# A change to a kernel

A Trainium2 kernel in Tile. Each change is traced through the code before it is run; then its result is given, and at the end why.

## The inputs

From the reference program:

~~~python
D_MODEL = 1024
BATCH = 1
SEQ = 256
DEPTH = 2
GRID_W = 64
CTX_LEN = 256
EPS = 1e-6
ROPE_BASE = 10000.0
SSM_HEADS = 16
SSM_HEAD_DIM = 64
SSM_INNER = SSM_HEADS * SSM_HEAD_DIM
SSM_GROUPS = 2
SSM_STATE = 128
SSM_CONV = 5
SSM_CHUNK = 128
SSM_CONV_DIM = SSM_INNER + 2 * SSM_GROUPS * SSM_STATE
SWA_Q_HEADS = 8
SWA_KV_HEADS = 2
SWA_HEAD_DIM = 128
SWA_WINDOW = 128
SWA_BLOCK = 128
MLA_HEADS = 8
MLA_Q_RANK = 384
MLA_KV_RANK = 256
MLA_NOPE = 128
MLA_ROPE = 64
MLA_QK = MLA_NOPE + MLA_ROPE
MLA_V = 128
MLA_Q_BLOCK = 128
N_BRANCH = 3
FFN_HIDDEN = -(-8 * D_MODEL // (3 * 256)) * 256
IN_WIDTHS = (
    SSM_CONV_DIM,
    2 * SSM_HEADS,
    SWA_KV_HEADS * SWA_HEAD_DIM,
    SWA_KV_HEADS * SWA_HEAD_DIM,
    MLA_KV_RANK,
    MLA_ROPE,
    SSM_INNER,
    SWA_Q_HEADS * SWA_HEAD_DIM,
    MLA_Q_RANK,
    N_BRANCH * D_MODEL,
)
N_KV_SPLITS = 6
KV_COLS = sum(IN_WIDTHS[:N_KV_SPLITS])
IN_COLS = sum(IN_WIDTHS)
kernel_name = 'hybrid_ssd_swa_mla_dit_block'
~~~

The reference program's inputs, by name, type and shape:

~~~text
x: float32 [1, 256, 1024]
c: float32 [1, 1024]
ctx: float32 [1, 256, 1024]
c_ctx: float32 [1024]
w_mod: float32 [2, 1024, 6144]
b_mod: float32 [2, 6144]
norm1_g: float32 [2, 1024]
norm2_g: float32 [2, 1024]
w_in: float32 [2, 1024, 7904]
ssm_conv_w: float32 [2, 5, 1536]
ssm_conv_b: float32 [2, 1536]
ssm_dt_bias: float32 [2, 2, 16]
ssm_a_log: float32 [2, 2, 16]
ssm_d: float32 [2, 16]
ssm_norm_g: float32 [2, 1024]
swa_q_norm_g: float32 [2, 128]
swa_k_norm_g: float32 [2, 128]
swa_sink: float32 [2, 8]
mla_q_lat_g: float32 [2, 384]
mla_kv_lat_g: float32 [2, 256]
w_mla_uq: float32 [2, 384, 1536]
w_mla_ukv: float32 [2, 256, 2048]
mla_q_norm_g: float32 [2, 192]
mla_k_norm_g: float32 [2, 192]
w_p_ssm: float32 [2, 1024, 1024]
w_p_swa: float32 [2, 1024, 1024]
w_p_mla: float32 [2, 1024, 1024]
w_out: float32 [2, 1024, 1024]
w_ffn_in: float32 [2, 1024, 5632]
w_ffn_out: float32 [2, 2816, 1024]
~~~

## The kernel

This version passes the check below. Parts that the changes do not touch are left out, as marked.

~~~python
# ... lines 1 to 5 stand in the diff
from concourse import mybir
F32 = mybir.dt.float32
F32R = mybir.dt.float32r
BF16 = mybir.dt.bfloat16
AF = mybir.ActivationFunctionType
ALU = mybir.AluOpType
AX = mybir.AxisListType
PSUM = bass.MemoryType.PSUM
DRAM = bass.MemoryType.DRAM
P = 128
D = 1024
KT = 8
SEQ = 256
CTX = 256
DEPTH = 2
# ... lines 21 to 25 left out
NEG = -1.0e30
# ... lines 27 to 33 stand in the diff
        self.n = 0
        self.c = es.enter_context(tc.tile_pool(name="const", bufs=1))
        self.lp = es.enter_context(tc.tile_pool(name="layer", bufs=1))
        self.sm = es.enter_context(tc.tile_pool(name="small", bufs=3))
# ... lines 38 to 43 stand in the diff
        return f"{s}_{self.n}"
    def U(self, dt=F32, name="u"):
        return self.u.tile([P, 512], dt, tag="u", name=self.nm(name))
    def S(self, shape, tag, dt=F32, bufs=None):
        return self.sm.tile(list(shape), dt, tag=tag, name=self.nm(tag), bufs=bufs)
    def PS(self, tag):
        return self.pp.tile([P, 512], F32, tag=tag, name=self.nm(tag), bufs={"mm": 4, "s": 2, "t": 2}[tag])
    def wraw(self, src, n):
        raw = self.w.tile([P, WB], F32, tag="raw", name=self.nm("raw"), bufs=3)
        self.nc.sync.dma_start(raw[:, :n], src)
        return raw
    def wsplit(self, src, n):
        nc = self.nc
        raw = self.wraw(src, n)
        hi = self.w.tile([P, WB], F32R, tag="hi", name=self.nm("hi"))
# ... lines 59 to 63 left out
        mm = self.nc.tensor.matmul
        mm(out, a[0], b[0], start=start, stop=False)
        mm(out, a[0], b[1], start=False, stop=False)
        mm(out, a[1], b[0], start=False, stop=stop)
    def hilo(self, hi, lo, src, scale=None):
        nc = self.nc
        if scale is None:
            nc.scalar.activation(hi, src, AF.Copy)
            nc.vector.tensor_tensor(lo, src, hi.bitcast(F32), ALU.subtract)
        else:
            nc.scalar.activation(hi, src, AF.Identity, scale=scale)
            nc.vector.scalar_tensor_tensor(lo, src, scale, hi.bitcast(F32), ALU.mult, ALU.subtract)
    def rsqrt(self, out, v):
        self.nc.gpsimd.tensor_tensor(out, v, self.mhalf[:, 0 : v.free_size()], ALU.pow)
    def setup(self):
# ... lines 79 to 89 left out
        self.g2 = load("g2", [P, DEPTH, KT])
# ... lines 91 to 99 left out
        th = self.S([P, KT, 2], "cth")
        self.cs = c.tile([P, KT, 2], F32, name="cs")
# ... lines 102 to 120 stand in the diff
            nc.vector.tensor_scalar(gm, o, 1.0, None, ALU.add)
# ... lines 122 to 128 stand in the diff
        hs = []
        for k in range(KT):
# ... lines 131 to 144 stand in the diff
            v = self.S([P, 2], "nv")
            nc.vector.tensor_scalar(v, st[:, 0:2], 1.0 / D, EPS, ALU.mult, ALU.add)
            rs = self.S([P, 2], "nrs")
            self.rsqrt(rs, v)
            dg = self.U(name="ndg")[:, 0:256]
            for j in range(2):
                nc.vector.tensor_scalar(dg[:, j * P : (j + 1) * P], self.ident, rs[:, j : j + 1], None, ALU.mult)
            bc = self.PS("t")
            nc.tensor.matmul(bc[:, 0:256], self.ones, dg, start=True, stop=True)
            for k in range(KT):
                t = self.U(name="nt")[:, 0:256]
                nc.vector.scalar_tensor_tensor(t, x(k, s), gm[:, k, s : s + 1], bc[:, 0:256], ALU.mult, ALU.mult)
                hi, lo = hs[k][0][:, c], hs[k][1][:, c]
# ... lines 158 to 163 stand in the diff
        hi, lo = self.wsplit(src, 1024)
        for k in range(KT):
            w = slice(k * P, (k + 1) * P)
            self.mm3(ps[:, :n], (hi[:, w], lo[:, w]), (act[k][0][:, cols], act[k][1][:, cols]), k == 0, k == KT - 1)
        return ps[:, :n]
    def lin_b(self, blocks, act, n, tts):
        pss = {tt: self.PS("mm") for tt in tts}
        k0, tot = 0, sum(b[1] for b in blocks)
        for src, nk in blocks:
            hi, lo = self.wsplit(src, nk * n)
            for tt in tts:
                for k in range(nk):
                    a = act[k0 + k]
                    c = slice(tt * P, (tt + 1) * P)
                    w = slice(k * n, (k + 1) * n)
# ... lines 179 to 184 stand in the diff
        def load(name, shape):
            t = lp.tile(list(shape), F32, tag="p_" + name, name=self.nm("p_" + name))
# ... lines 187 to 189 left out
        for name, shape in (("convw", [P, 12, 5]), ("convb", [P, 12]), ("rowp", [P, 32 + 32 + 16 + 8]),
                            ("ssm_ng", [P, KT]), ("gswa", [P, 2]), ("gmla", [P, 2]), ("glat", [P, 5])):
# ... lines 192 to 209 left out
        for i in range(2):
# ... lines 211 to 214 left out
            for key, src, w, g in (("rs", ropes, P, gr[:, i * P : (i + 1) * P]), ("rm", ropem, 64, g)):
# ... lines 216 to 222 left out
                p[key].append(t)
    def rope(self, out, x, tab, tt, nh, w, tmp):
# ... lines 225 to 230 left out
        for b in range(2):
            for a in range(2):
                o = slice(a * 2 * f + b * f, a * 2 * f + b * f + f)
                i = slice(a * 2 * f + (1 - b) * f, a * 2 * f + (1 - b) * f + f)
# ... lines 235 to 243 stand in the diff
            ps = self.PS("s")
            score(ps, nk)
            rmax = self.S([P, 1], "rmax", bufs=4)
            nc.vector.tensor_reduce(rmax, ps[:, :nk], AX.X, ALU.max)
            nm = self.S([P, 1], "nm", bufs=4)
            if sink is None:
                nc.vector.tensor_scalar(nm, rmax, -scale, None, ALU.mult)
            else:
                nc.vector.tensor_scalar(nm, rmax, -scale, sink[1], ALU.mult, ALU.min)
            pt = self.U(name="prob")
            den = self.S([P, 1], "den", bufs=4)
            nc.scalar.activation(pt[:, :nk], ps[:, :nk], AF.Exp, bias=nm, scale=scale, accum_out=den)
            if sink is not None:
                es = self.S([P, 1], "esink", bufs=4)
                nc.scalar.activation(es, nm, AF.Exp, bias=sink[0])
# ... lines 259 to 264 stand in the diff
            s = col // 2
            if s not in groups:
                groups[s] = (kts, [(self.U(F32R, "pth"), self.U(F32R, "ptl")) for _ in range(len(kts) // 2)])
# ... lines 268 to 273 stand in the diff
                self.mm3(O[:, s * 256 : s * 256 + 256], vt(k), (pts[i // 2][0][:, c], pts[i // 2][1][:, c]),
                         i == 0, i == len(kts) - 1)
        n = 256 * len(groups)
        self.hilo(yhi[:, :n], ylo[:, :n], O[:, :n])
    def ssm_inproj(self, l, h):
        nc, d, p = self.nc, self.d, self.p
        tts = range(4)
        lat = self.lat = self.lp.tile([P, 4, 320], F32, tag="lat", name=self.nm("lat"))
# ... lines 282 to 288 stand in the diff
            nc.scalar.activation(lat[:, tt, :], ps[:, 0:320], AF.Copy)
            nc.scalar.activation(sq[:, 0:256], ps[:, 0:256], AF.Square, accum_out=ssl[:, tt : tt + 1])
            nc.scalar.activation(sq[:, 256:320], ps[:, 256:320], AF.Square, accum_out=ssl[:, 4 + tt : 5 + tt])
        nc.vector.tensor_scalar(ssl[:, 0:4], ssl[:, 0:4], 1.0 / 256, EPS, ALU.mult, ALU.add)
        nc.vector.tensor_scalar(ssl[:, 4:8], ssl[:, 4:8], 1.0 / 64, EPS, ALU.mult, ALU.add)
        rsl = self.S([P, 8], "rsl", bufs=1)
        self.rsqrt(rsl, ssl)
        for tt in tts:
            nc.vector.tensor_scalar(lat[:, tt, 0:256], lat[:, tt, 0:256], rsl[:, tt : tt + 1], None, ALU.mult)
            nc.vector.tensor_scalar(lat[:, tt, 256:320], lat[:, tt, 256:320], rsl[:, 4 + tt : 5 + tt], None, ALU.mult)
# ... lines 299 to 302 left out
        nc.scalar.activation(e, e, AF.Exp, scale=-1.0)
# ... lines 304 to 316 left out
        ps = self.PS("t")
# ... lines 318 to 335 left out
        ps = self.PS("t")
# ... lines 337 to 340 left out
    def conv_tile(self, l, h, m, cols):
        nc, p = self.nc, self.p
        n = cols.stop - cols.start
        ns = n // 256
        ps = self.lin_a(self.d["w_xbc"][l, m], h, cols)
        pad = self.S([P, 2, 260], "cpad", bufs=2)
        nc.gpsimd.memset(pad[:, 0:ns, 0:2], 0.0)
        nc.gpsimd.memset(pad[:, 0:ns, 258:260], 0.0)
        nc.scalar.activation(pad[:, 0:ns, 2:258], ps.rearrange("p (s t) -> p s t", s=ns), AF.Copy)
        v = self.U(name="cv")
        v3 = v[:, :n].rearrange("p (s t) -> p s t", s=ns)
        w = p["convw"]
        nc.vector.tensor_scalar(v3, pad[:, 0:ns, 0:256], w[:, m, 0:1], p["convb"][:, m : m + 1], ALU.mult, ALU.add)
        for j in range(1, 5):
            nc.vector.scalar_tensor_tensor(v3, pad[:, 0:ns, j : j + 256], w[:, m, j : j + 1], v3, ALU.mult, ALU.add)
        th = self.U(name="cth")
# ... lines 357 to 368 stand in the diff
                for g in range(2):
                    o = (j * 2 + g) * P
                    nc.tensor.transpose(ps[:, o : o + P], self.bT[g][:, (2 * i + j) * P : (2 * i + j + 1) * P], self.ident)
# ... lines 372 to 380 stand in the diff
                    nc.tensor.transpose(ps[:, i * P : (i + 1) * P], vs[i][:, tt * P : (tt + 1) * P], self.ident)
                t = self.U(name="xs")
                nc.scalar.activation(t, ps, AF.Copy)
                self.xs[tt, g] = t
    def zproj(self, l, h, tts):
# ... lines 386 to 398 stand in the diff
            return ap.unsqueeze(2).to_broadcast([P, 8, 64])
        v8 = lambda t: t.rearrange("p (h w) -> p h w", h=8)
        bt = lambda tt: self.btok[tt // 2][:, (tt % 2) * 256 + g * P : (tt % 2) * 256 + g * P + P]
        def state(tt, dr, prev):
            xd = self.U(name="xd")
            nc.gpsimd.tensor_tensor(v8(xd), v8(self.xs[tt, g]), b64(self.wd[:, tt, dr, hs]), ALU.mult)
            ps = self.PS("s")
            nc.tensor.matmul(ps, bt(tt), xd, start=True, stop=True)
            hn = self.U(name="hst")
            if prev is None:
                nc.scalar.activation(hn, ps, AF.Copy)
# ... lines 410 to 416 left out
        hin[0, 0] = state(3, 0, hin[0, 3])
# ... lines 418 to 423 stand in the diff
            nc.tensor.matmul(ps[:, 0:P], self.bT[g][:, tc_], self.cTt[g][:, tc_], start=True, stop=True)
            cb = self.S([P, 2, P], "cb", bufs=2)
# ... lines 426 to 428 left out
            xs = self.xs[tt, g]
            nc.gpsimd.tensor_tensor(v8(xf), v8(xs), b64(self.dt[:, tt, 0, hs]), ALU.mult)
            nc.gpsimd.tensor_tensor(v8(xb), v8(xs), b64(self.dt[:, tt, 1, hs]), ALU.mult)
            yd = self.PS("s")
            for q in range(2):
                e = [self.U(name="ef"), self.U(name="eb")]
                for dr in range(2):
                    r0 = tt * 32 + dr * 16 + 8 * g + 4 * q
                    nc.scalar.dma_start(e[dr].rearrange("p (h i) -> p h i", h=4),
                                        self.scr[r0 : r0 + 4, :].partition_broadcast(P))
# ... lines 439 to 447 left out
                nc.vector.tensor_tensor(e3(e[1]), e3(e[0]), cb[:, 1].unsqueeze(1).to_broadcast([P, 4, P]), ALU.mult)
# ... lines 449 to 454 stand in the diff
            nc.vector.tensor_tensor(xs, xs, yd, ALU.add)
            for dr in range(2):
                if (dr, tt) in hin:
                    ps = self.PS("t")
                    nc.tensor.matmul(ps, self.cTt[g][:, tc_], hin[dr, tt], start=True, stop=True)
# ... lines 460 to 474 stand in the diff
        nc.vector.tensor_scalar(v[:, :n], v[:, :n], 1.0 / D, 4 * EPS, ALU.mult, ALU.add)
        rs = self.S([P, 4], "ssr", bufs=1)
        self.rsqrt(rs[:, :n], v[:, :n])
        for tt in tts:
            for g in range(2):
                nc.vector.tensor_scalar(self.z[tt, g], self.z[tt, g], rs[:, tt : tt + 1], None, ALU.mult)
        ys = []
        for m in range(KT):
            ps = self.PS("t")
            for tt in tts:
                nc.tensor.transpose(ps[:, tt * P : (tt + 1) * P], self.z[tt, m // 4][:, (m % 4) * P : (m % 4 + 1) * P], self.ident)
            yh, yl = self.U(F32R, "yh"), self.U(F32R, "yl")
            self.hilo(yh[:, : n * P], yl[:, : n * P], ps[:, : n * P], scale=p["ssm_ng"][:, m : m + 1])
            ys.append((yh, yl))
# ... lines 489 to 495 stand in the diff
        ss = self.S([P, 4, 2], "ssk", bufs=1)
        for tt in range(4):
            o = slice((tt % 2) * 256, (tt % 2) * 256 + 256)
            nc.scalar.activation(kr[tt // 2][:, o], pss[tt][:, 0:256], AF.Copy)
            sq = self.U(name="sq")
            for j in range(2):
                nc.scalar.activation(sq[:, 0:P], pss[tt][:, j * P : (j + 1) * P], AF.Square, accum_out=ss[:, tt, j : j + 1])
            self.hilo(vh[tt // 2][:, o], vl[tt // 2][:, o], pss[tt][:, 256:512])
        v = ss.rearrange("p a b -> p (a b)")
        nc.vector.tensor_scalar(v, v, 1.0 / P, EPS, ALU.mult, ALU.add)
        rs = self.S([P, 4, 2], "rsk", bufs=1)
        self.rsqrt(rs.rearrange("p a b -> p (a b)"), v)
        for i in range(2):
            x = kr[i].rearrange("p (a w) -> p a w", a=4)
            nc.vector.tensor_tensor(x, x, rs[:, 2 * i : 2 * i + 2].rearrange("p a b -> p (a b)").unsqueeze(2).to_broadcast([P, 4, P]), ALU.mult)
        ro = self.U(name="ro")
        tmp = self.U(name="rt")
        for tt in range(2):
            o = slice(tt * 256, tt * 256 + 256)
            w3 = lambda t: t[:, o].rearrange("p (h w) -> p h w", h=2)
            self.rope(w3(ro), w3(kr[0]), p["rs"][1], tt, 2, P, w3(tmp))
        self.kT = []
        for g in range(2):
            ps = self.PS("t")
            for tt in range(4):
                src = (ro if tt < 2 else kr[1])[:, (tt % 2) * 256 + g * P : (tt % 2) * 256 + g * P + P]
                nc.tensor.transpose(ps[:, tt * P : (tt + 1) * P], src, self.ident)
            kh, kl = self.U(F32R, "kTh"), self.U(F32R, "kTl")
            self.hilo(kh[:, 0:256], kl[:, 0:256], ps[:, 0:256])
# ... lines 525 to 534 stand in the diff
            qr[tt] = self.U(name="qraw")
            nc.scalar.activation(qr[tt], pss[tt], AF.Copy)
            sq = self.U(name="sq")
            nc.scalar.activation(sq, pss[tt], AF.Square)
            nc.vector.tensor_reduce(ss[:, tt, :], sq.rearrange("p (h w) -> p h w", h=4), AX.X, ALU.add)
        nt = len(tts) * 4
        v = ss.rearrange("p a b -> p (a b)")[:, :nt]
        nc.vector.tensor_scalar(v, v, 1.0 / P, EPS, ALU.mult, ALU.add)
        rs = self.S([P, 4, 4], "rsq", bufs=1)
        self.rsqrt(rs.rearrange("p a b -> p (a b)")[:, :nt], v)
        v4 = lambda t: t.rearrange("p (h w) -> p h w", h=4)
        for tt in tts:
# ... lines 547 to 552 left out
        for i in range(4):
            ps = self.PS("t")
# ... lines 555 to 557 left out
            self.hilo(qh[:, 0:256], ql[:, 0:256], ps[:, 0:256])
            if n == 512:
                self.hilo(qh[:, 256:512], ql[:, 256:512], ps[:, 256:512], scale=p["gswa"][:, 0:1])
            qT.append((qh, ql))
        vh, vl = self.vs
        kh, kl = self.kT[g]
# ... lines 564 to 570 stand in the diff
                def f(ps, nk):
                    k0 = 0 if tt < 2 else 256
                    a = (qT[i][0][:, c], qT[i][1][:, c])
                    self.mm3(ps[:, :nk], a, (kh[:, k0 : k0 + nk], kl[:, k0 : k0 + nk]), True, tt >= 2)
                    if tt < 2:
                        o = slice((1 - tt) * P, (1 - tt) * P + P)
                        nc.tensor.matmul(ps[:, o], self.identb, self.maskb[:, tt, :], start=False, stop=True)
# ... lines 578 to 587 stand in the diff
        for j in range(2):
            ps = self.PS("t")
            for tt in range(4):
                nc.tensor.transpose(ps[:, tt * P : (tt + 1) * P], self.lat[:, tt, j * P : (j + 1) * P], self.ident)
            a, b = self.U(F32R, "ckh"), self.U(F32R, "ckl")
            self.hilo(a, b, ps, scale=p["glat"][:, 3 + j : 4 + j])
            self.ckT.append((a, b))
        kro, tmp = self.U(name="kro"), self.U(name="rt")
        for tt in range(4):
            o = slice(tt * P, tt * P + 64)
            w3 = lambda t: t.unsqueeze(1)
            self.rope(w3(kro[:, o]), w3(self.lat[:, tt, 256:320]), p["rm"][1] if tt < 2 else p["gkr"][1], tt, 1, 64, w3(tmp[:, o]))
            nc.vector.tensor_copy(kro[:, tt * P + 64 : tt * P + P], kro[:, o])
        ps = self.PS("t")
        for tt in range(4):
            nc.tensor.transpose(ps[:, tt * P : (tt + 1) * P], kro[:, tt * P : (tt + 1) * P], self.ident)
# ... lines 604 to 610 stand in the diff
            cq[tt] = self.U(name="cq")
            nc.scalar.activation(cq[tt][:, 0:384], pss[tt][:, 0:384], AF.Copy)
            sq = self.U(name="sq")
            nc.scalar.activation(sq[:, 0:384], pss[tt][:, 0:384], AF.Square, accum_out=ss[:, tt : tt + 1])
        n = len(tts)
        nc.vector.tensor_scalar(ss[:, :n], ss[:, :n], 1.0 / 384, EPS, ALU.mult, ALU.add)
        rs = self.S([P, 4], "rscq", bufs=1)
        self.rsqrt(rs[:, :n], ss[:, :n])
        for tt in tts:
            nc.vector.tensor_scalar(cq[tt][:, 0:384], cq[tt][:, 0:384], rs[:, tt : tt + 1], None, ALU.mult)
        self.cqT = []
        for j in range(3):
            ps = self.PS("t")
            for tt in tts:
                nc.tensor.transpose(ps[:, tt * P : (tt + 1) * P], cq[tt][:, j * P : (j + 1) * P], self.ident)
# ... lines 626 to 635 stand in the diff
        ss = self.S([P, 4, 2], "ssk", bufs=1)
        for tt in range(4):
            o = slice((tt % 2) * 256, (tt % 2) * 256 + 256)
            pv = pss[tt].rearrange("p (h c w) -> p h c w", h=2, c=2)
            o3 = lambda t: t[:, o].rearrange("p (h w) -> p h w", h=2)
            nc.scalar.activation(o3(kr[tt // 2]), pv[:, :, 0, :], AF.Copy)
            sq = self.U(name="sq")
            for j in range(2):
                nc.scalar.activation(sq[:, 0:P], pv[:, j, 0, :], AF.Square, accum_out=ss[:, tt, j : j + 1])
            self.hilo(o3(vh[tt // 2]), o3(vl[tt // 2]), pv[:, :, 1, :])
        v = ss.rearrange("p a b -> p (a b)")
        nc.vector.tensor_scalar(v, v, 1.0 / P, EPS, ALU.mult, ALU.add)
        rs = self.S([P, 4, 2], "rsk", bufs=1)
# ... lines 649 to 653 left out
        for j in range(2):
            ps = self.PS("t")
            for tt in range(4):
                nc.tensor.transpose(ps[:, tt * P : (tt + 1) * P],
                                    kr[tt // 2][:, (tt % 2) * 256 + j * P : (tt % 2) * 256 + j * P + P], self.ident)
# ... lines 659 to 665 stand in the diff
            qr[tt] = self.U(name="qraw")
            nc.scalar.activation(qr[tt][:, 0:384], pss[tt][:, 0:384], AF.Copy)
            sq = self.U(name="sq")
            nc.scalar.activation(sq[:, 0:384], pss[tt][:, 0:384], AF.Square)
            nc.vector.tensor_reduce(ss[:, tt, 0:2], sq[:, 0:256].rearrange("p (h w) -> p h w", h=2), AX.X, ALU.add)
            nc.vector.tensor_reduce(ss[:, tt, 2:4], sq[:, 256:384].rearrange("p (h w) -> p h w", h=2), AX.X, ALU.add)
        nt = len(tts)
        nc.vector.tensor_scalar(ss[:, :nt, 0:2], ss[:, :nt, 0:2], 1.0 / P, EPS, ALU.mult, ALU.add)
        nc.vector.tensor_scalar(ss[:, :nt, 2:4], ss[:, :nt, 2:4], 1.0 / 64, EPS, ALU.mult, ALU.add)
        rs = self.S([P, 4, 4], "rsq", bufs=1)
        self.rsqrt(rs.rearrange("p a b -> p (a b)")[:, : 4 * nt], ss.rearrange("p a b -> p (a b)")[:, : 4 * nt])
        rot = {}
        for tt in tts:
# ... lines 679 to 689 left out
        for j in range(2):
            ps = self.PS("t")
# ... lines 692 to 694 left out
            self.hilo(a[:, :n], b[:, :n], ps[:, :n], scale=p["gmla"][:, 0:1])
            qT.append((a, b))
            ps = self.PS("t")
            for tt in tts:
                nc.tensor.transpose(ps[:, tt * P : (tt + 1) * P], rot[tt][:, j].rearrange("p c w -> p (c w)"), self.ident)
            a = self.U(F32R, "qR")
# ... lines 701 to 707 stand in the diff
            def vt(k):
                o = slice((k % 2) * 256 + j * P, (k % 2) * 256 + j * P + P)
                return vh[k // 2][:, o], vl[k // 2][:, o]
            def score(tt):
                c = slice(tt * P, (tt + 1) * P)
                def f(ps, nk):
                    k0 = 0 if tt < 2 else 256
                    ks = slice(k0, k0 + nk)
                    self.mm3(ps[:, :nk], (qT[j][0][:, c], qT[j][1][:, c]), (kh[:, ks], kl[:, ks]), True, False)
                    nc.tensor.matmul(ps[:, :nk], qR[j][:, c], rh[:, ks], start=False, stop=False)
# ... lines 718 to 735 stand in the diff
        for m in range(KT):
            ps = self.lin_a(self.d["w_p"][l, b, m], ys, cols)
            t = gates[m][:, :n]
            nc.vector.scalar_tensor_tensor(t, t, 1.0, ps, ALU.add, ALU.mult)
# ... lines 740 to 750 stand in the diff
            t = self.U(name="x")
# ... lines 752 to 790 stand in the diff
            self.hilo(a[:, :n], b[:, :n], merged[m][:, :n])
# ... lines 792 to 801 stand in the diff
            t = self.U(name="fg")
            nc.scalar.activation(t[:, :n], ps, AF.Tanh, scale=0.5)
            nc.vector.scalar_tensor_tensor(t[:, :n], t[:, :n], 1.0, ps, ALU.add, ALU.mult)
            ps = self.lin_a(d["w_fi"][l, 2 * i + 1], h, cols)
            nc.vector.tensor_tensor(t[:, :n], t[:, :n], ps, ALU.mult)
# ... lines 807 to 819 stand in the diff
            for nk in (8, 8, 6):
                hi, lo = self.wsplit(d["w_fo"][l, m][:, k0 * P : (k0 + nk) * P], nk * P)
                for k in range(nk):
                    w = slice(k * P, (k + 1) * P)
# ... lines 824 to 838 stand in the diff
    with ExitStack() as es:
        Kern(tc, nc, d, es).run()
def pack(i):
    f = np.float32
    L = DEPTH
    ca = np.ascontiguousarray
    o = {}
    def part(v, *lead):
        return ca(np.moveaxis(v.reshape(*lead, -1, P), -1, -2))
    def wa(w):
        n, k, m = w.shape
        return ca(w.reshape(n, k // P, P, m // P, P).transpose(0, 3, 2, 1, 4)).reshape(n, m // P, P, -1)
    def wb(w, nk):
        n, k, m = w.shape
        return ca(w.reshape(n, k // (P * nk), nk, P, m).transpose(0, 1, 3, 2, 4)).reshape(n, k // (P * nk), P, nk * m)
# ... lines 854 to 860 stand in the diff
    w = i["w_in"]
    cuts = np.cumsum([0, 1536, 32, 256, 256, 256, 64, 1024, 1024, 384, 3072])
    xbc, dt, k, v, ckv, kr, z, q, cq, gt = [w[:, :, cuts[j] : cuts[j + 1]] for j in range(10)]
    o["w_xbc"] = wa(xbc)
    o["w_ckd"] = wb(np.concatenate([ckv, kr, dt], axis=-1), 2)
    o["w_kv"] = wb(np.concatenate([k, v], axis=-1), 2)
    o["w_q"] = np.stack([wb(q[:, :, g * 512 : g * 512 + 512], 2) for g in range(2)], axis=1)
    o["w_z"] = np.stack([wb(z[:, :, g * 512 : g * 512 + 512], 2) for g in range(2)], axis=1)
    o["w_cq"] = wb(cq, 2)
    o["w_g"] = wa(gt)
    uq = i["w_mla_uq"].reshape(L, 384, 4, 2, 192)
# ... lines 872 to 896 left out
        return np.stack([c, c], axis=2).reshape(SEQ, w), np.stack([-s, s], axis=2).reshape(SEQ, w)
# ... lines 898 to 917 left out
~~~

## The check

Each version is built for the chip and then run in the instruction-level simulator with its race detector on. The run must end, and the outputs must be finite and agree with the reference within bounds. A version can fail by a data race, a semaphore race, a deadlock, NaN or inf, wrong values, a read of memory that it has not written, or a refusal by the build. The simulator fills memory that was never written with NaN and refuses most reads of bytes that still belong to an earlier tile. Tile gives a tile its slot at its first write; tiles of one tag take their slots in the order in which the code first writes them, while other ready work may be reordered; a deadlock over slots is found when the kernel is built. The race detector takes semaphore waits and drains, with what follows from them, as order. Queue order serves between TensorE's matmuls and transposes, except in the row-tile case below; on another engine it does not order a compute instruction's write after an earlier compute instruction's read, whatever the distance. It also counts as data races, when nothing orders them, two engines on one PSUM bank and 32-partition quadrant, reads included; two matmuls from different row tiles of one tiling mode into one bank and quadrant; and two Pool instructions in which different Q7 cores both read or both write the same 16 partitions, the cores being counted from each operand's start partition. A wait on an engine's compute instruction covers its earlier compute instructions. Most reads of SBUF or PSUM bytes last written under another tensor's name are refused, padding included.

## Change 1, to the kernel above

~~~diff
--- before.py
+++ after.py
@@ -1,5 +1,6 @@
 import math
 from contextlib import ExitStack
+from itertools import chain
 import numpy as np
 import concourse.bass as bass
 import concourse.tile as tile
@@ -27,7 +28,20 @@
 SWA_SCALE = 128 ** -0.5
 MLA_SCALE = 192 ** -0.5
 WB = 1024
-NU = 74
+NU = 67
+def weave(main, fill):
+    acc = 0.0
+    while True:
+        try:
+            acc += next(main) or 0
+        except StopIteration as e:
+            return e.value
+        while acc >= 1:
+            acc -= 1
+            next(fill, None)
+def drain(gen):
+    for _ in gen:
+        pass
 class Kern:
     def __init__(self, tc, nc, d, es):
         self.tc, self.nc, self.d, self.es = tc, nc, d, es
@@ -38,6 +52,7 @@
         self.w = es.enter_context(tc.tile_pool(name="wts", bufs=2))
         self.u = es.enter_context(tc.tile_pool(name="units", bufs=NU))
         self.pp = es.enter_context(tc.tile_pool(name="psum", bufs=4, space=PSUM))
+        self.nacc = es.enter_context(tc.tile_pool(name="nacc", bufs=1))
         self.dr = es.enter_context(tc.tile_pool(name="scr", bufs=1, space=DRAM))
     def nm(self, s):
         self.n += 1
@@ -102,19 +117,42 @@
         nc.scalar.activation(th, self.cT, AF.Tanh, scale=0.5)
         nc.vector.scalar_tensor_tensor(self.cs, th, 1.0, self.cT, ALU.add, ALU.mult)
         nc.vector.tensor_scalar(self.cs, self.cs, 0.5, None, ALU.mult)
+        self.crow = c.tile([P, 2, D], F32, name="crow")
+        nc.scalar.dma_start(self.crow, d["crow"].partition_broadcast(P))
+        self.junk = c.tile([P, D], BF16, name="junk")
+        for s in range(2):
+            th = self.w.tile([P, WB], F32, tag="raw", name=self.nm("raw"), bufs=3)
+            nc.scalar.activation(th, self.crow[:, s, :], AF.Tanh, scale=0.5)
+            nc.vector.scalar_tensor_tensor(th, th, 1.0, self.crow[:, s, :], ALU.add, ALU.mult)
+            nc.vector.tensor_scalar(self.crow[:, s, :], th, 0.5, None, ALU.mult)
         self.mod = [c.tile([P, 48, 2], F32, name=f"mod{l}") for l in range(DEPTH)]
         self.gm = [[c.tile([P, KT, 2], F32, name=f"gm{l}{i}") for i in range(2)] for l in range(DEPTH)]
-    def modulation(self, l, ch):
+    def mod_pe(self, l, ch):
         nc = self.nc
         ps = self.PS("t")
         for m in range(8):
-            raw = self.wraw(self.d["w_mod"][l, ch * 8 + m], 1024)
+            raw = self.wraw(self.d["w_mod0"][m], 1024)
             for k in range(KT):
                 nc.tensor.matmul(ps[:, 2 * m : 2 * m + 2], raw[:, k * P : (k + 1) * P], self.cs[:, k, :],
                                  start=(k == 0), stop=(k == KT - 1))
         o = self.mod[l][:, ch * 8 : ch * 8 + 8, :]
+        nc.vector.tensor_copy(o, ps[:, 0:16].rearrange("p (m s) -> p m s", s=2))
+        self.mod_end(l, ch)
+    def mod_dve(self, l, ch):
+        nc = self.nc
+        for m in range(8):
+            raw = self.wraw(self.d["w_modT"][l, ch * 8 + m], 1024)
+            for s in range(2):
+                nc.vector.tensor_tensor_reduce(self.junk, raw, self.crow[:, s, :], 1.0, 0.0, ALU.mult, ALU.add,
+                                               self.mod[l][:, ch * 8 + m, s : s + 1])
+            if m == 7:
+                self.mod_end(l, ch)
+            yield
+    def mod_end(self, l, ch):
+        nc = self.nc
+        o = self.mod[l][:, ch * 8 : ch * 8 + 8, :]
         b = self.bmod[:, l, ch * 8 : ch * 8 + 8].unsqueeze(2).to_broadcast([P, 8, 2])
-        nc.vector.tensor_tensor(o, ps[:, 0:16].rearrange("p (m s) -> p m s", s=2), b, ALU.add)
+        nc.vector.tensor_tensor(o, o, b, ALU.add)
         if ch in (1, 4):
             g = (self.g1 if ch == 1 else self.g2)[:, l, :].unsqueeze(2).to_broadcast([P, KT, 2])
             gm = self.gm[l][0 if ch == 1 else 1]
@@ -122,7 +160,7 @@
             nc.vector.tensor_tensor(gm, gm, g, ALU.mult)
         elif ch in (2, 5):
             nc.vector.tensor_scalar(o, o, 0.5, None, ALU.mult)
-    def norm(self, l, which, streams, x):
+    def norm(self, l, which, streams, x, accs):
         nc = self.nc
         gm = self.gm[l][which]
         sh = self.mod[l][:, which * 24 : which * 24 + 8, :]
@@ -131,14 +169,7 @@
             hs.append((self.U(F32R, "hh"), self.U(F32R, "hl")))
         for s in streams:
             c = slice(s * 256, s * 256 + 256)
-            acc = self.U(name="nacc")[:, 0:256]
-            for k in range(KT):
-                if k == 0:
-                    nc.scalar.activation(acc, x(k, s), AF.Square)
-                else:
-                    sq = self.U(name="nsq")[:, 0:256]
-                    nc.scalar.activation(sq, x(k, s), AF.Square)
-                    nc.vector.tensor_tensor(acc, acc, sq, ALU.add)
+            acc = accs[s]
             st = self.PS("t")
             for j in range(2):
                 nc.tensor.matmul(st[:, j : j + 1], acc[:, j * P : (j + 1) * P], self.ones[:, 0:1], start=True, stop=True)
@@ -158,6 +189,15 @@
                 nc.scalar.activation(hi, t, AF.Identity, bias=sh[:, k, s : s + 1])
                 nc.vector.scalar_tensor_tensor(lo, t, sh[:, k, s : s + 1], hi.bitcast(F32), ALU.add, ALU.subtract)
         return hs
+    def sq_acc(self, accs, k, s, ap):
+        nc = self.nc
+        if k == 0:
+            accs[s] = self.nacc.tile([P, 256], F32, tag=f"nacc{s}", name=self.nm("nacc"))
+            nc.scalar.activation(accs[s], ap, AF.Square)
+        else:
+            sq = self.U(name="nsq")[:, 0:256]
+            nc.scalar.activation(sq, ap, AF.Square)
+            nc.vector.tensor_tensor(accs[s], accs[s], sq, ALU.add)
     def lin_a(self, src, act, cols):
         ps = self.PS("mm")
         n = cols.stop - cols.start
@@ -179,6 +219,7 @@
                     self.mm3(pss[tt][:, :n], (a[0][:, c], a[1][:, c]), (hi[:, w], lo[:, w]),
                              k0 + k == 0, k0 + k == tot - 1)
             k0 += nk
+            yield
         return pss
     def params(self, l):
         nc, d, lp = self.nc, self.d, self.lp
@@ -235,9 +276,8 @@
                 nc.vector.tensor_tensor(tmp[:, :, o], x[:, :, i],
                                         tab[:, 1, tt, o].unsqueeze(1).to_broadcast([P, nh, f]), ALU.mult)
         nc.vector.tensor_tensor(out, out, tmp, ALU.add)
-    def attend(self, qts, scale, sink, vt, yhi, ylo):
-        nc = self.nc
-        O = self.PS("t")
+    def attend(self, qts, scale, sink, vt, yhi, ylo, fill):
+        nc = self.nc
         groups = {}
         for (score, kts, col) in qts:
             nk = len(kts) * P
@@ -259,6 +299,7 @@
                 nc.vector.tensor_tensor(den, den, es, ALU.add)
             nc.vector.reciprocal(den, den)
             nc.vector.tensor_scalar(pt[:, :nk], pt[:, :nk], den, None, ALU.mult)
+            yield fill / len(qts)
             tp = self.PS("t")
             for i in range(len(kts)):
                 nc.tensor.transpose(tp[:, i * P : (i + 1) * P], pt[:, i * P : (i + 1) * P], self.ident)
@@ -268,6 +309,7 @@
             for j, (ph, pl) in enumerate(groups[s][1]):
                 o = lambda x: x.rearrange("p (k q) -> p k q", k=2)[:, :, (col % 2) * P : (col % 2) * P + P]
                 self.hilo(o(ph), o(pl), tp[:, j * 256 : j * 256 + 256].rearrange("p (k q) -> p k q", k=2))
+        O = self.PS("t")
         for s, (kts, pts) in groups.items():
             for i, k in enumerate(kts):
                 c = slice((i % 2) * 256, (i % 2) * 256 + 256)
@@ -282,7 +324,7 @@
         dt = self.S([P, 4, 32], "dt", bufs=1)
         sq = self.U(name="sq")
         ssl = self.S([P, 8], "ssl", bufs=1)
-        pss = self.lin_b([(d["w_ckd"][l, i], 2) for i in range(4)], h, 352, tts)
+        pss = yield from self.lin_b([(d["w_ckd"][l, i], 2) for i in range(4)], h, 352, tts)
         for tt in tts:
             ps = pss[tt]
             nc.vector.tensor_tensor(dt[:, tt, :], ps[:, 320:352], p["dtb"], ALU.add)
@@ -357,12 +399,16 @@
         nc.scalar.activation(th[:, :n], v[:, :n], AF.Tanh)
         nc.vector.scalar_tensor_tensor(v[:, :n], th[:, :n], 1.0, v[:, :n], ALU.add, ALU.mult)
         return v
-    def ssm_conv(self, l, h, last):
+    def ssm_conv(self, l, h, last, fill):
         nc = self.nc
         full, lat = slice(0, 512), slice(0, 256)
-        self.bT = [self.conv_tile(l, h, 8 + g, full) for g in range(2)]
-        self.cTt = [self.conv_tile(l, h, 10 + g, lat if last else full) for g in range(2)]
-        self.btok = []
+        self.bT, self.cTt, self.btok, self.xs = [], [], [], {}
+        for g in range(2):
+            self.bT.append(self.conv_tile(l, h, 8 + g, full))
+            yield fill
+        for g in range(2):
+            self.cTt.append(self.conv_tile(l, h, 10 + g, lat if last else full))
+            yield fill
         for i in range(2):
             ps = self.PS("t")
             for j in range(2):
@@ -372,9 +418,11 @@
             t = self.U(name="btok")
             nc.scalar.activation(t, ps, AF.Copy)
             self.btok.append(t)
-        self.xs = {}
         for g in range(2):
-            vs = [self.conv_tile(l, h, 4 * g + i, full) for i in range(4)]
+            vs = []
+            for i in range(4):
+                vs.append(self.conv_tile(l, h, 4 * g + i, full))
+                yield fill
             for tt in range(4):
                 ps = self.PS("t")
                 for i in range(4):
@@ -386,13 +434,13 @@
         nc = self.nc
         self.z = {}
         for g in range(2):
-            pss = self.lin_b([(self.d["w_z"][l, g, i], 2) for i in range(4)], h, 512, tts)
+            pss = yield from self.lin_b([(self.d["w_z"][l, g, i], 2) for i in range(4)], h, 512, tts)
             for tt in tts:
                 t = self.U(name="z")
                 nc.scalar.activation(t, pss[tt], AF.Tanh, scale=0.5)
                 nc.vector.scalar_tensor_tensor(t, t, 1.0, pss[tt], ALU.add, ALU.mult)
                 self.z[tt, g] = t
-    def ssm_core(self, l, g, ytts):
+    def ssm_core(self, l, g, ytts, fill):
         nc, p = self.nc, self.p
         hs = slice(8 * g, 8 * g + 8)
         def b64(ap):
@@ -418,6 +466,7 @@
         hin[1, 1] = state(2, 1, hin[1, 2])
         hin[0, 1] = state(0, 0, hin[0, 0])
         hin[1, 0] = state(1, 1, hin[1, 1])
+        yield fill
         for tt in ytts:
             tc_ = slice(tt * P, (tt + 1) * P)
             ps = self.PS("t")
@@ -449,6 +498,8 @@
                 for i in range(4):
                     o = slice((4 * q + i) * 64, (4 * q + i) * 64 + 64)
                     c = slice(i * P, (i + 1) * P)
+                    if i == 0:
+                        yield fill / 2
                     nc.tensor.matmul(yd[:, o], mf[:, c], xf[:, o], start=True, stop=False)
                     nc.tensor.matmul(yd[:, o], e[1][:, c], xb[:, o], start=False, stop=True)
             nc.gpsimd.tensor_tensor(v8(xs), v8(xs), b64(p["dskip"][:, hs]), ALU.mult)
@@ -460,15 +511,15 @@
                     t = xf if dr == 0 else xb
                     nc.vector.tensor_tensor(v8(t), v8(ps), b64(self.efg[:, tt, dr, hs]), ALU.mult)
                     nc.gpsimd.tensor_tensor(xs, xs, t, ALU.add)
-            z = self.z[tt, g]
-            nc.vector.tensor_tensor(z, z, xs, ALU.mult)
     def ssm_out(self, tts):
         nc, p = self.nc, self.p
         ss = self.S([P, 4, 2], "ssy", bufs=1)
         for tt in tts:
             sq = self.U(name="sq")
             for g in range(2):
-                nc.scalar.activation(sq, self.z[tt, g], AF.Square, accum_out=ss[:, tt, g : g + 1])
+                z = self.z[tt, g]
+                nc.vector.tensor_tensor(z, z, self.xs[tt, g], ALU.mult)
+                nc.scalar.activation(sq, z, AF.Square, accum_out=ss[:, tt, g : g + 1])
         n = len(tts)
         v = self.S([P, 4], "ssv", bufs=1)
         nc.vector.tensor_tensor(v[:, :n], ss[:, :n, 0], ss[:, :n, 1], ALU.add)
@@ -489,7 +540,7 @@
         return ys
     def swa_kv(self, l, h):
         nc, p = self.nc, self.p
-        pss = self.lin_b([(self.d["w_kv"][l, i], 2) for i in range(4)], h, 512, range(4))
+        pss = yield from self.lin_b([(self.d["w_kv"][l, i], 2) for i in range(4)], h, 512, range(4))
         vh = [self.U(F32R, "vh") for _ in range(2)]
         vl = [self.U(F32R, "vl") for _ in range(2)]
         kr = [self.U(name="kraw") for _ in range(2)]
@@ -525,10 +576,10 @@
             self.hilo(kh[:, 256:512], kl[:, 256:512], ps[:, 256:512], scale=p["gswa"][:, 1:2])
             self.kT.append((kh, kl))
         self.vs = (vh, vl)
-    def swa_group(self, l, h, g, tts):
+    def swa_group(self, l, h, g, tts, ys, fill):
         nc, p = self.nc, self.p
         n = len(tts) * P
-        pss = self.lin_b([(self.d["w_q"][l, g, i], 2) for i in range(4)], h, 512, tts)
+        pss = yield from self.lin_b([(self.d["w_q"][l, g, i], 2) for i in range(4)], h, 512, tts)
         qr = {}
         ss = self.S([P, 4, 4], "ssq", bufs=1)
         for tt in tts:
@@ -564,7 +615,7 @@
         def vt(k):
             o = slice((k % 2) * 256 + g * P, (k % 2) * 256 + g * P + P)
             return vh[k // 2][:, o], vl[k // 2][:, o]
-        ys = []
+        yield fill
         for i in range(4):
             def score(tt):
                 c = slice(tt * P, (tt + 1) * P)
@@ -578,10 +629,9 @@
                 return f
             hd = 4 * g + i
             yh, yl = self.U(F32R, "yh"), self.U(F32R, "yl")
-            self.attend([(score(tt), (0, 1, 2, 3) if tt < 2 else (2, 3), tt) for tt in tts], SWA_SCALE,
-                        (p["sink"][:, hd : hd + 1], p["nsink"][:, hd : hd + 1]), vt, yh, yl)
+            yield from self.attend([(score(tt), (0, 1, 2, 3) if tt < 2 else (2, 3), tt) for tt in tts], SWA_SCALE,
+                        (p["sink"][:, hd : hd + 1], p["nsink"][:, hd : hd + 1]), vt, yh, yl, fill)
             ys.append((yh, yl))
-        return ys
     def mla_prep(self, l, h, tts):
         nc, p = self.nc, self.p
         self.ckT = []
@@ -604,7 +654,7 @@
         kh, kl = self.U(F32R, "krh"), self.U(F32R, "krl")
         self.hilo(kh, kl, ps)
         self.kr = (kh, kl)
-        pss = self.lin_b([(self.d["w_cq"][l, i], 2) for i in range(4)], h, 384, tts)
+        pss = yield from self.lin_b([(self.d["w_cq"][l, i], 2) for i in range(4)], h, 384, tts)
         cq = {}
         ss = self.S([P, 4], "sscq", bufs=1)
         for tt in tts:
@@ -626,10 +676,10 @@
             a, b = self.U(F32R, "cqh"), self.U(F32R, "cql")
             self.hilo(a[:, : n * P], b[:, : n * P], ps[:, : n * P], scale=p["glat"][:, j : j + 1])
             self.cqT.append((a, b))
-    def mla_pair(self, l, hp, tts):
+    def mla_pair(self, l, hp, tts, ys, fill):
         nc, p = self.nc, self.p
         n = len(tts) * P
-        pss = self.lin_b([(self.d["w_ukv"][l, hp], 2)], self.ckT, 512, range(4))
+        pss = yield from self.lin_b([(self.d["w_ukv"][l, hp], 2)], self.ckT, 512, range(4))
         vh = [self.U(F32R, "vh") for _ in range(2)]
         vl = [self.U(F32R, "vl") for _ in range(2)]
         kr = [self.U(name="kraw") for _ in range(2)]
@@ -659,7 +709,7 @@
             kh, kl = self.U(F32R, "kTh"), self.U(F32R, "kTl")
             self.hilo(kh, kl, ps, scale=p["gmla"][:, 1:2])
             kT.append((kh, kl))
-        pss = self.lin_b([(self.d["w_uq"][l, hp][:, 0:768], 2), (self.d["w_uq"][l, hp][:, 768:1152], 1)], self.cqT, 384, tts)
+        pss = yield from self.lin_b([(self.d["w_uq"][l, hp][:, 0:768], 2), (self.d["w_uq"][l, hp][:, 768:1152], 1)], self.cqT, 384, tts)
         qr = {}
         ss = self.S([P, 4, 4], "ssq", bufs=1)
         for tt in tts:
@@ -701,7 +751,7 @@
             nc.scalar.activation(a[:, :n], ps[:, :n], AF.Copy)
             nc.vector.tensor_tensor(a[64:128, :n], ps[64:128, :n], a[64:128, :n].bitcast(F32), ALU.subtract)
             qR.append(a)
-        ys = []
+        yield fill
         for j in range(2):
             kh, kl = kT[j]
             rh, rl = self.kr
@@ -718,18 +768,16 @@
                     nc.tensor.matmul(ps[:, :nk], qR[j][0:64, c], rl[0:64, ks], start=False, stop=True)
                 return f
             yh, yl = self.U(F32R, "yh"), self.U(F32R, "yl")
-            self.attend([(score(tt), (0, 1, 2, 3) if tt < 2 else (2, 3), tt) for tt in tts], MLA_SCALE, None, vt, yh, yl)
+            yield from self.attend([(score(tt), (0, 1, 2, 3) if tt < 2 else (2, 3), tt) for tt in tts], MLA_SCALE, None, vt, yh, yl, fill)
             ys.append((yh, yl))
-        return ys
-    def gates(self, l, b, h, cols):
+    def gates(self, l, b, h, cols, out):
         n = cols.stop - cols.start
-        out = []
         for m in range(KT):
             ps = self.lin_a(self.d["w_g"][l, b * 8 + m], h, cols)
             t = self.U(name="gate")
             self.nc.scalar.activation(t[:, :n], ps, AF.Tanh, scale=0.5)
             out.append(t)
-        return out
+            yield
     def branch(self, l, b, ys, gates, merged, cols):
         nc = self.nc
         n = cols.stop - cols.start
@@ -740,11 +788,13 @@
             if merged is not None:
                 mg = merged[m][:, :n]
                 nc.vector.tensor_tensor(mg, mg, t, ALU.add)
-        return gates if merged is None else merged
-    def residual(self, l, ps, ch, m, src, dst, streams):
+            yield
+    def residual(self, l, ps, ch, m, src, dst, streams, accs):
         for s in streams:
             self.nc.vector.scalar_tensor_tensor(dst(m, s), ps[:, s * 256 : s * 256 + 256], self.mod[l][:, ch * 8 + m, s : s + 1],
                                                 src(m, s), ALU.mult, ALU.add)
+            if accs is not None:
+                self.sq_acc(accs, m, s, dst(m, s))
     def load_x(self):
         xs = []
         for k in range(KT):
@@ -752,39 +802,43 @@
             self.nc.scalar.dma_start(t, self.d["xT"][:, k, :])
             xs.append(t)
         return lambda k, s: xs[k][:, s * 256 : s * 256 + 256]
-    def layer(self, l, x):
+    def layer(self, l, x, accs):
         nc, d = self.nc, self.d
         last = l == DEPTH - 1
         cols = slice(0, 256) if last else slice(0, 512)
         n = cols.stop
         tts = range(2) if last else range(4)
         streams = (0,) if last else (0, 1)
-        self.params(l)
-        h = self.norm(l, 0, (0, 1), x)
-        self.ssm_inproj(l, h)
-        self.ssm_conv(l, h, last)
-        self.zproj(l, h, tts)
+        if l == 0:
+            self.params(l)
+        h = self.norm(l, 0, (0, 1), x, accs)
+        gt = [[], [], []]
+        drain(self.ssm_inproj(l, h))
+        fill = chain(self.zproj(l, h, tts), self.swa_kv(l, h), self.gates(l, 0, h, cols, gt[0]))
+        weave(self.ssm_conv(l, h, last, 0), fill)
         for g in range(2):
-            self.ssm_core(l, g, tts)
-        gt = self.gates(l, 0, h, cols)
+            weave(self.ssm_core(l, g, tts, 2.0), fill)
+        drain(fill)
         ys = self.ssm_out(tts)
-        merged = self.branch(l, 0, ys, gt, None, cols)
-        for ch in ((2, 3, 4, 5) if l == 0 else (2, 3)):
-            self.modulation(l, ch)
-        self.swa_kv(l, h)
+        merged = gt[0]
+        fill = chain(self.branch(l, 0, ys, gt[0], None, cols), self.gates(l, 1, h, cols, gt[1]))
         ys = []
         for g in range(2):
-            ys += self.swa_group(l, h, g, tts)
-        gt = self.gates(l, 1, h, cols)
-        merged = self.branch(l, 1, ys, gt, merged, cols)
-        self.mla_prep(l, h, tts)
-        for ch in ((0, 1) if l == 0 else (4, 5)):
-            self.modulation(1, ch)
-        gt = self.gates(l, 2, h, cols)
+            weave(self.swa_group(l, h, g, tts, ys, 1.6), fill)
+        drain(fill)
+        fill = chain(self.branch(l, 1, ys, gt[1], merged, cols), self.gates(l, 2, h, cols, gt[2]))
         ys = []
+        weave(self.mla_prep(l, h, tts), fill)
         for hp in range(4):
-            ys += self.mla_pair(l, hp, tts)
-        merged = self.branch(l, 2, ys, gt, merged, cols)
+            weave(self.mla_pair(l, hp, tts, ys, 1.6), fill)
+        drain(fill)
+        if l == 0:
+            mod = chain(self.mod_dve(0, 2), self.mod_dve(0, 4), self.mod_dve(0, 3), self.mod_dve(0, 5),
+                        *[self.mod_dve(1, ch) for ch in (1, 0, 2, 4, 3, 5)])
+        else:
+            mod = iter(())
+        for _ in self.branch(l, 2, ys, gt[2], merged, cols):
+            next(mod, None)
         mg = []
         for m in range(KT):
             a, b = self.U(F32R, "mgh"), self.U(F32R, "mgl")
@@ -792,10 +846,13 @@
             mg.append((a, b))
         if l == 0:
             x = self.load_x()
+        accs = {}
         for m in range(KT):
             ps = self.lin_a(d["w_o"][l, m], mg, cols)
-            self.residual(l, ps, 2, m, x, x, streams)
-        h = self.norm(l, 1, streams, x)
+            self.residual(l, ps, 2, m, x, x, streams, accs)
+            next(mod, None)
+            next(mod, None)
+        h = self.norm(l, 1, streams, x, accs)
         acts = []
         for i in range(HT):
             ps = self.lin_a(d["w_fi"][l, 2 * i], h, cols)
@@ -807,13 +864,17 @@
             a, b = self.U(F32R, "ah"), self.U(F32R, "al")
             self.hilo(a[:, :n], b[:, :n], t[:, :n])
             acts.append((a, b))
-        lat, ctx = [], []
+            next(mod, None)
+            next(mod, None)
+            next(mod, None)
+        drain(mod)
+        if not last:
+            self.params(l + 1)
+        xo, accs = x, None
         if l == 0:
-            lat = [self.U(name="xl") for _ in range(4)]
-            ctx = [self.U(name="xc") for _ in range(4)]
-            xo = lambda k, s: (lat, ctx)[s][k // 2][:, (k % 2) * 256 : (k % 2) * 256 + 256]
-        else:
-            xo = x
+            xl = [[self.U(name="xl") for _ in range(4)] for _ in range(2)]
+            xo = lambda k, s: xl[s][k // 2][:, (k % 2) * 256 : (k % 2) * 256 + 256]
+            accs = {}
         for m in range(KT):
             ps = self.PS("mm")
             k0 = 0
@@ -824,15 +885,19 @@
                     a = acts[k0 + k]
                     self.mm3(ps[:, :n], (hi[:, w], lo[:, w]), (a[0][:, :n], a[1][:, :n]), k0 + k == 0, k0 + k == HT - 1)
                 k0 += nk
-            self.residual(l, ps, 5, m, x, xo, streams)
-        return xo
+            self.residual(l, ps, 5, m, x, xo, streams, accs)
+        return xo, accs
     def run(self):
         self.setup()
         x = self.load_x()
-        for ch in (1, 0):
-            self.modulation(0, ch)
+        accs = {}
+        for s in range(2):
+            for k in range(KT):
+                self.sq_acc(accs, k, s, x(k, s))
+        drain(self.mod_dve(0, 1))
+        self.mod_pe(0, 0)
         for l in range(DEPTH):
-            x = self.layer(l, x)
+            x, accs = self.layer(l, x, accs)
         for k in range(KT):
             self.nc.sync.dma_start(self.d["out"][:, k, :], x(k, 0))
 def trace(tc, nc, d):
@@ -854,7 +919,9 @@
     xc = np.concatenate([i["x"][0], i["ctx"][0]], axis=0)
     o["xT"] = ca(xc.T.reshape(KT, P, 512).transpose(1, 0, 2))
     o["cT"] = ca(np.stack([i["c"][0], i["c_ctx"]], axis=-1).reshape(KT, P, 2).transpose(1, 0, 2))
-    o["w_mod"] = wa(i["w_mod"])
+    o["w_mod0"] = wa(i["w_mod"][0:1, :, 0:1024])[0]
+    o["w_modT"] = ca(i["w_mod"].transpose(0, 2, 1)).reshape(L, 48, P, D)
+    o["crow"] = ca(np.stack([i["c"][0], i["c_ctx"]]))
     o["b_mod"] = ca(part(i["b_mod"], L).transpose(1, 0, 2))
     o["g1"] = ca(part(i["norm1_g"], L).transpose(1, 0, 2))
     o["g2"] = ca(part(i["norm2_g"], L).transpose(1, 0, 2))
~~~

### Trace

1. Hunks in order, what each alters.
- `NU` goes 74 → 67; `weave` and `drain` are added.
- New pool `nacc` (bufs=1); const tiles `crow` [P,2,1024] F32 and `junk` BF16; setup takes tag "raw".
- `modulation` splits into `mod_pe` (PSUM tag "t", `w_mod0`), `mod_dve` (tag "raw", `tensor_tensor_reduce`) and `mod_end`.
- `norm` takes `accs`; `sq_acc` writes tags nacc0/nacc1 and unit "nsq".
- `lin_b` yields after each block. `attend` yields `fill / len(qts)`, and its `O` ("t") moves after the loop.
- `ssm_inproj`, `ssm_conv`, `zproj`, `ssm_core`, `swa_kv`, `swa_group`, `mla_prep`, `mla_pair`, `gates` and `branch` become generators. The z product moves to `ssm_out`.
- `residual` feeds `sq_acc`. `layer` weaves phases, calls `params(l + 1)` early, and spreads modulation over `mod`.
- `pack` gets `w_mod0`, `w_modT` and `crow`.

2. SBUF total. `crow` is 8 KiB per partition, `junk` 2 KiB, nacc 2 KiB: 12 KiB more. Seven units of 2 KiB fewer is 14 KiB less. Net shrinkage, so no space question.

3. Modulation data. `w_modT` is [L,6144,1024] reshaped to [L,48,128,1024], so partition p of tile ch*8+m holds the row of one output. Its product with silu(c), summed along the free dimension, gives that output. `th, th, 1.0, crow` then `0.5` is 0.5(tanh(c/2)+1)c. `wa(...)[0]` gives [8,P,1024], and `self.d["w_mod0"][m]` fits it. The reduce has one fp32 column as its accumulator; only `junk` is bf16. The Trainium skill does not state this call's builder signature.

4. Are the modulation chunks ready in time? Each `mod_dve` yields 8 times, with `mod_end` before the eighth. Branch 2 gives 8 nexts: (0,2) is done before `residual(l, ps, 2, ...)`. The `w_o` loop gives 16: (0,4) and (0,3) are done before `norm(l, 1, ...)`. The FFN gives 22*3 = 66 nexts against 56 remaining steps, and `drain(mod)` covers any rest. (0,0) and (0,1) come from `run`. Every chunk precedes its reader.

5. PSUM tag "mm" has 4 slots. `lin_b` as filler holds 4 across yields (zproj, swa_kv). The main stream then is `ssm_core`, whose printed tiles are "s" and "t". `ssm_conv` uses "mm", but runs with fill 0, so `acc` never reaches 1. For `swa_group` and `mla_pair`, `next(main) or 0` adds 0 at the `lin_b` yields, and the filler is `branch` or `gates`, whose `lin_a` ends within one step. No crossing here.

6. Params. `self.params(l + 1)` reuses the bufs=1 tags after the FFN's first half. The printed remainder of layer 0 reads `acts`, `x` and `self.mod`, not `self.p`. Harmless.

7. Does the unit pool (tag "u", 67 slots) hold? A unit is live from its first write to its last access, and first writes follow code order. SSM, layer 0, second `ssm_core`, filler step 13: h 16, bT+cTt 2, xs 8, z 8, core about 11 (hin 6, xf, xb, e, mf), and swa_kv's 10 (vh/vl 4, kr[1], ro, kT 4). That is about 55, so it fits.

8. FFN at i=21: x 8, h 16, acts 42, `t` 1 = 67. Exactly full. h ends at the second `lin_a`, before the last pair is written. It fits.

9. SWA in layer 0. At the start: h 16, V/K 8, SSM ys 16, gt[0] 8 = 48. Attention adds qT 8, `pt` 1 and pts 6 (two pairs for the latent group, one for the context group) = 63. As heads finish, qT drops by 2 and ys grows by 2. Group 1 is safe with branch 0 finished. Group 0 gives 1.6 + 16*0.4 = 8 steps. In double precision, 0.6000000000000001+0.4 rounds to 1.0, and later sums land on 1+2^-52 or above, so the eighth step does come at the sixteenth attend yield. SSM ys are released, and group 1 peaks at about 63. This margin holds.

10. MLA in layer 0. Before it, `drain(fill)` finishes gates 1. The new filler is `chain(self.branch(l, 1, ys, gt[1], merged, cols), self.gates(l, 2, ...))`. Live units:
- h: 8 pairs = 16, still read by gates 2.
- merged (gt[0]): 8.
- gt[1]: 8.
- SWA ys: 8 heads × 2 = 16, read by branch 1.
Total 48.

11. When does branch 1 first run? `weave(self.mla_prep(l, h, tts), fill)`: the only yields of `mla_prep` come through `lin_b`'s bare `yield`, worth 0, so no filler step occurs. It leaves ckT 2×2 = 4, `self.kr` 2 and cqT 3×2 = 6. Even with cq's 4 counted as live at its end, it is 48+16 = 64, which fits. After it: 60, and all 12 new ones are read by pair 0 or later pairs.

12. `mla_pair` hp=0. Its first nonzero yield is `yield fill`, after `qR.append(a)`. Before that, in order: vh 2, vl 2, kr 2 → 66, with `sq` → 67. `sq` then ends: 66. For j=0 the transposes read both kr tiles, and `kh` takes slot 67. `kl` needs a 68th. Both kr units stay live, because j=1 reads `kr[tt // 2][:, ... + j * P ...]`. Even with kr gone, the values kept until the yield are vh/vl 4, kT 4, qT 4 and qR 2 = 14, giving 74.

13. Could reordering free a slot? The 16 SWA ys end only with branch 1's eight `lin_a` calls, and these need "mm" tiles. In code order the four "mm" tiles of the `w_uq` `lin_b` come first. They can be computed ahead, but their evacuation writes `qr[tt] = self.U(name="qraw")`, a unit whose first write comes after `kl`. They therefore fill all four banks, and branch 1 gets none. The h units wait for gates 2, behind branch 1. The cycle is: `kl` waits for a unit slot, units wait for branch 1, branch 1 waits for an "mm" slot, and the "mm" slots wait for qraw, which stands behind `kl`. The former order ran branch 1 and gates 2 in full before the pairs, which removed both SWA ys and h.

14. Left-out lines in `mla_pair` can only add units; none can end h, SWA ys, gt[1] or cqT before later printed reads.

15. Weighing. The modulation, early params and PSUM weaving show no fault in printed lines. The unit pool runs out in layer 0, first MLA pair, on any allowed schedule, and the slot check during the build would meet this before any simulated value. The forecast is a slot deadlock.

Verdict before the run: it deadlocks (chance of passing: 6 in 100).

### Result

The version deadlocked.

~~~text
DeadlockException: Deadlock detected!
Tile p_gmla_2058_9877 (needed by I-9878, InstDMACopy from kernel.py::228) is waiting for a slot of tag 'p_gmla' of pool 'layer' (bufs=1); all of that tag's slots are held by p_gmla_50_313.
Tile cpad_2266_11096 (needed by I-11097, InstMemset from kernel.py::389) is waiting for a slot of tag 'cpad' of pool 'small' (bufs=2); all of that tag's slots are held by cpad_2252_11008, cpad_2259_11052.
Tile mm_1078_5104 (needed by I-5111, InstMatmult from kernel.py::80) is waiting for a slot of tag 'mm' of pool 'psum' (bufs=4); all of that tag's slots are held by mm_1046_4961, mm_1047_4962, mm_1048_4963, mm_1049_4964.
Tile kTl_1045_4958 (needed by I-4960, InstTensorScalarPtr from kernel.py::90) is waiting for a slot of tag 'u' of pool 'units' (bufs=67); all of that tag's slots are held by ckh_976_4656, ckh_979_4665, ckl_977_4657, ckl_980_4666, cqh_1013_4851, cqh_1016_4860, cqh_1019_4869, cql_1014_4852, cql_1017_4861, cql_1020_4870, gate_414_2139, gate_422_2197, gate_437_2275, gate_445_2333, gate_460_2411, gate_468_2469, gate_482_2543, gate_490_2601, gate_791_3926, gate_804_3978, gate_836_4089, gate_862_4197, gate_893_4323, gate_916_4411, gate_951_4542, gate_972_4623, hh_63_358, hh_65_360, hh_67_362, hh_69_3 [cut]
Tile hi_1119_5264 (needed by I-5266, InstActivation from kernel.py::75) is waiting for a slot of tag 'hi' of pool 'wts' (bufs=2); all of that tag's slots are held by hi_1080_5107, hi_1091_5157.
Tile raw_1189_5562 (needed by I-5563, InstDMACopy from kernel.py::68) is waiting for a slot of tag 'raw' of pool 'wts' (bufs=3); all of that tag's slots are held by raw_1118_5262, raw_1141_5366, raw_1164_5474.
If the tiles on a line above must be live at the same time, raise bufs= for their tag or give some of them another tag.
  line 980, in kernel: with tile.TileContext(nc) as tc:
~~~

## Trying a fix

Steps 12 and 13 found this fault. `kTl_1045` is the refused 68th of 67 units; `mm_1046` to `mm_1049` are the `w_uq` banks, and `mm_1078` is branch 1's first. Branch 1 must finish before `mla_prep`, and gates 2 must release h within pair 0.

~~~diff
--- before.py
+++ after.py
@@ -827,9 +827,10 @@
             weave(self.swa_group(l, h, g, tts, ys, 1.6), fill)
         drain(fill)
-        fill = chain(self.branch(l, 1, ys, gt[1], merged, cols), self.gates(l, 2, h, cols, gt[2]))
+        drain(self.branch(l, 1, ys, gt[1], merged, cols))
+        fill = self.gates(l, 2, h, cols, gt[2])
         ys = []
         weave(self.mla_prep(l, h, tts), fill)
         for hp in range(4):
-            weave(self.mla_pair(l, hp, tts, ys, 1.6), fill)
+            weave(self.mla_pair(l, hp, tts, ys, 3.0), fill)
         drain(fill)
         if l == 0:
~~~

MLA now starts with 24 units in layer 0. All eight gates come in pair 0, whose counted peaks are about 62 in layer 0 and 63 in layer 1, where x adds 4. At 1.6, pair 1 of layer 1 would reach 69. Left-out temporaries may add one or two units. The FFN still fills 67 exactly, and values and races were never reached, so some risk remains. Chance of passing: 77 in 100.

The patched version passed the check.

The pass confirms both lines together. It does not confirm the unit peaks or the need for 3.0 over 1.6; nothing ran on a chip. The patch cures the fault. It gives up branch 1 as a filler for the pairs. "Branch 1 must finish before `mla_prep`" is too strong: by step 11 `mla_prep` fits, so by the count draining before the first pair would do. `mm_1078` as branch 1's tile is inferred.

## Why change 1 failed

The rule, given with the check and borne out by the message, is that a slot comes at first write, in code order within a tag. A filler step written after the tile that needs a slot can still run first, as ready work, but only if it needs no slot that is held by, or due first to, work stuck behind that tile. Branch 1's steps need "mm" slots, and the `w_uq` tiles hold all four. The kernel before the change wrote branch 1 and gates 2 in full before `mla_pair`, so SWA ys and h were gone. The patched version drains branch 1 there and hands out all of gates 2 within the first pair.

On a chip. The build stops while the instructions are being ordered, so no program exists and nothing reaches a chip.

The trace in hindsight. The forecast of a deadlock was right. Steps 10, 11 and 13 decided it, with the 60 live units and the "mm" cycle correct. Step 12 is false in "`kl` needs a 68th" for j=0 and in "Both kr units stay live": tag "t" has two banks, so the j=1 transposes can run first and release both kr. The tile that waits is the second head's: 60 + 4 + 4 = 68. Step 13 holds once its `kl` is read as the second head's; its "mm" banks are borne out. The pass of the patched version also settles what step 3 left open, the `tensor_tensor_reduce` call, and contradicts nothing in the conclusions of steps 2 to 9. Step 14 rested on left-out lines.

To carry over. When work that frees pool slots is turned into a filler, find the yield at which it reaches the step that frees them, which may be its last, and sum the live units up to there. Where the sum is too large, check whether the filler can run ahead, or whether a slot that it needs itself, of PSUM or of another tag, can be held by tiles whose release waits for the same pool.
